# A change to a kernel

A Trainium2 kernel in raw Bass. Each change is traced through the code before it is run; then its result is given, and at the end why.

## The inputs

From the reference program:

~~~python
D_MODEL = 1024
BATCH = 1
SEQ = 1024
DEPTH = 2
GRID_W = 64
CTX_LEN = 256
N_MIXERS = 3
N_MOD = 6
EPS = 1e-6
F32 = jnp.float32
GLA_HEADS = 4
GLA_DK = D_MODEL // 2
GLA_DV = D_MODEL
GLA_HK = GLA_DK // GLA_HEADS
GLA_HV = GLA_DV // GLA_HEADS
GLA_GATE_RANK = 16
GLA_TAU = 16.0
GLA_CHUNK = 64
GLA_IN = 2 * GLA_DK + 2 * GLA_DV
MLA_HEADS = 8
MLA_NOPE = 128
MLA_ROPE = 64
MLA_QK = MLA_NOPE + MLA_ROPE
MLA_V = 128
MLA_Q_RANK = 256
MLA_KV_RANK = 128
MLA_IN = MLA_Q_RANK + MLA_KV_RANK + MLA_ROPE
MLA_QBLOCK = 128
ROPE_THETA = 10000.0
SSM_INNER = 2 * D_MODEL
SSM_HEADDIM = 64
SSM_HEADS = SSM_INNER // SSM_HEADDIM
SSM_STATE = 128
SSM_GROUPS = 4
SSM_CONV = 3
SSM_CHUNK = 64
SSM_BC = SSM_GROUPS * SSM_STATE
SSM_XBC = SSM_INNER + 2 * SSM_BC
SSM_IN = SSM_INNER + SSM_XBC + 2 * SSM_HEADS
FFN_HIDDEN = 2816
FFN_CONV = 3
N_GLA = len(range(0, DEPTH, N_MIXERS))
N_MLA = len(range(1, DEPTH, N_MIXERS))
N_SSM = len(range(2, DEPTH, N_MIXERS))
~~~

The reference program's inputs, by name, type and shape:

~~~text
x: float32 [1, 1024, 1024]
c: float32 [1, 1024]
ctx: float32 [1, 256, 1024]
c_ctx: float32 [1024]
ada_w: float32 [2, 1024, 6144]
ada_b: float32 [2, 6144]
norm_mix_w: float32 [2, 1024]
norm_ffn_w: float32 [2, 1024]
ffn_w_up: float32 [2, 1024, 5632]
ffn_conv_w: float32 [2, 3, 5632]
ffn_conv_b: float32 [2, 5632]
ffn_w_down: float32 [2, 2816, 1024]
gla_w_in: float32 [1, 1024, 3072]
gla_w_g1: float32 [1, 2, 1024, 16]
gla_w_g2: float32 [1, 2, 16, 512]
gla_b_g: float32 [1, 2, 512]
gla_norm_w: float32 [1, 256]
gla_w_out: float32 [1, 1024, 1024]
mla_w_in: float32 [1, 1024, 448]
mla_q_a_norm: float32 [1, 256]
mla_w_uq: float32 [1, 256, 1536]
mla_kv_a_norm: float32 [1, 128]
mla_w_ukv: float32 [1, 128, 2048]
mla_q_norm: float32 [1, 192]
mla_k_norm: float32 [1, 192]
mla_w_out: float32 [1, 1024, 1024]
ssm_w_in: float32 [0, 1024, 5184]
ssm_conv_w: float32 [0, 3, 3072]
ssm_conv_b: float32 [0, 3072]
ssm_dt_bias: float32 [0, 2, 32]
ssm_a_log: float32 [0, 2, 32]
ssm_d: float32 [0, 32]
ssm_norm_w: float32 [0, 2048]
ssm_w_out: float32 [0, 2048, 1024]
~~~

## The kernel

This version passes the check below. Parts that the changes do not touch are left out, as marked.

~~~python
from contextlib import ExitStack, contextmanager
import numpy as np
import concourse.bass as bass
from concourse import mybir
F32 = mybir.dt.float32
F32R = mybir.dt.float32r
ACT = mybir.ActivationFunctionType
ALU = mybir.AluOpType
AX = mybir.AxisListType
P = 128
D = 1024
KD = D // P
CTX, SEQ = 256, 1024
T = CTX + SEQ
NT = T // P
EPS = 1e-6
BANK = 512
# ... lines 18 to 33 left out
def lead(groups):
    return BANK - groups[0][1]
def split_passes(w_hi, w_lo, x_hi, x_lo):
    return ((w_hi, x_hi), (w_hi, x_lo), (w_lo, x_hi))
class Chip:
    def __init__(self, nc, ctx):
        self.nc, self.ctx, self.n = nc, ctx, 0
        self.stage_sems = []
        self.ps = ctx.enter_context(nc.psum_tensor("ps", [P, 8, BANK], F32))
        self.psf = self.ps[:, :, :].rearrange("p b n -> p (b n)")
        self.total = self.at("squares_total", 218, [P, T])
    def at(self, name, kb, shape, dt=F32):
# ... lines 46 to 60 left out
def modulation(c, cT_d, adaw_d, adab_d, normw_d, ones_d, x, x_d, total):
# ... lines 62 to 65 left out
    c.ident = c.at("ident", 18.5, [P, P])
# ... lines 67 to 71 left out
    row = c.at("row", 64, [2, R, BANK])
    cond_hi = c.at("cond_hi", 63.25, [P, KD, 2], F32R)
    cond_lo = c.at("cond_lo", 63.5, [P, KD, 2], F32R)
    w = c.at("adaw", 70, [P, R, KD, BANK])
    w_hi = c.at("adaw_hi", 118, [P, R, KD, BANK], F32R)
    w_lo = c.at("adaw_lo", 166, [P, R, KD, BANK], F32R)
# ... lines 78 to 80 left out
    sq = c.at("x_sq", 214, [P, BANK])
# ... lines 82 to 84 left out
    with c.stage() as block:
        @block.sync
        def _(sp):
            for dst, src in ((cond[:, :, :], cT_d), (bias[:, :], adab_d), (c.normw[:, :, :], normw_d),
                             (c.ones[:, :], ones_d[0]), (c.ident[:, :], ones_d[1])):
# ... lines 90 to 135 left out
        def _(pe):
# ... lines 137 to 148 left out
            def turn(i, s):
                pe.wait_ge(row_copied, i * R + s + 1)
                pe.nop(nofuse=True)
                for j in range(4):
                    mm = pe.transpose(c.ps[:, 3 + s, 2 * j:2 * j + 2],
                                      row[:, s, j * P:(j + 1) * P], c.ident[0:2, 0:2])
# ... lines 155 to 199 left out
def normalise(c, block, layer, which, x, h_hi, h_lo, kb, first, seqs, total=None):
# ... lines 201 to 217 left out
    def _(act):
# ... lines 219 to 224 left out
        act.activation(total[:, span], c.psf[:, pad:pad + n], ACT.Ln, scale=1.0 / D,
# ... lines 226 to 266 left out
    def _(pe):
        if summing:
            pe.wait_ge(added, KD)
        for t, m in groups:
            mm = pe.matmul(c.psf[:, pad + t - first:pad + t - first + m], c.ones[:, :], total[:, t:t + m],
# ... lines 272 to 274 left out
def project(c, block, w_d, tiles, kt, x_hi, x_lo, groups, kb, evacuate, on="scalar", beside=None,
# ... lines 276 to 308 left out
    def _(pe):
        pe.sem_inc(done, 2)
        def product(s, k, at, t, m):
            for a, b in split_passes(w_hi, w_lo, x_hi, x_lo):
                mm = pe.matmul(c.psf[:, at:at + m], a[:, s, k, :], b[:, k, t:t + m],
                               start=(k == 0 and a is w_hi and b is x_hi), stop=(k == kt - 1 and a is w_lo))
            return mm
        if ready is not None:
            pe.wait_ge(split, 4)
            for k in range(kt):
                pe.wait_ge(ready, k + 1)
                for s in range(2):
                    for t, m in groups:
                        mm = product(s, k, 3 * s * BANK + pad + t - groups[0][0], t, m)
                    if k == kt - 1:
                        mm.then_inc(done, 1)
        if tokens is not None:
            turn, finished, value = tokens
            def share(g, work):
                t, m = groups[g]
                for s, k in work:
                    mm = product(s, k, 3 * s * BANK + pad + t, t, m)
# ... lines 331 to 346 left out
        with pe.Fori(0 if ready is None and tokens is None else 1, tiles // 2, 1) as i:
            for s in range(2):
                pe.wait_ge(split, i * 2 + s + 3)
                pe.wait_ge(read, i * 2 + s + 1)
                for t, m in groups:
                    for k in range(kt):
                        mm = product(s, k, 3 * s * BANK + pad + t - groups[0][0], t, m)
# ... lines 354 to 372 left out
    def _(eng):
        eng.sem_inc(read, 2)
        def tile(i, s):
# ... lines 376 to 378 left out
            evacuate(eng, i * 2 + s, c.psf[:, 3 * s * BANK + pad:3 * s * BANK + pad + n]).then_inc(read, 1)
# ... lines 380 to 404 left out
def gla_low_rank(c, block, wg1_d, h_hi, h_lo, g1, kb, psum_read):
# ... lines 406 to 423 left out
    def _(pe):
        pe.wait_ge(split, 1)
        pe.wait_ge(*psum_read)
        for t, m in ALL:
            for k in range(KD):
                for a, b in split_passes(w_hi, w_lo, h_hi, h_lo):
                    mm = pe.matmul(c.psf[0:64, pad + t:pad + t + m], a[:, k, :], b[:, k, t:t + m],
# ... lines 431 to 434 left out
    def _(act):
        act.wait_ge(done, 1)
        act.wait_ge(ones_set, 1)
        for q in (0, 32):
            act.activation(g1[q:q + RANK, :], c.psf[q:q + RANK, pad:pad + T], ACT.Copy).then_inc(read, 1)
# ... lines 440 to 504 left out
def gla_scan(c, qk, v, o, g1, tree_d, mask_d, w2_d, vr_d):
# ... lines 506 to 532 left out
    E_PS, TREE_PS, O_PS, KS_PS, GATE_PS = 0, 3 * BANK, 5 * BANK, 6 * BANK, 7 * BANK
    def begins(s):
        return isinstance(s, int) and s == 0
# ... lines 536 to 545 left out
    with c.stage() as block:
# ... lines 547 to 569 left out
        def _(pe):
# ... lines 571 to 577 left out
            def gate(s, d):
                q = 32 * d
                pe.wait_ge(g1_copied, s * 2 + (d + 1))
                pe.matmul(c.psf[:, GATE_PS:GATE_PS + BANK], g1s[q:q + RANK + 1, :],
                          w2[q:q + RANK + 1, :], start=True, stop=True).then_inc(gate_done, 1)
            def decay(s, u):
# ... lines 584 to 586 left out
                for n, a in enumerate((lg_hi, lg_lo)):
                    for t in range(0, NBLK * P, BANK):
                        m = min(BANK, NBLK * P - t)
                        mm = pe.matmul(c.psf[:, E_PS + t:E_PS + t + m], a[:, d, h * P:(h + 1) * P],
                                       tree[:, d, t:t + m], start=(n == 0), stop=(n == 1))
                mm.then_inc(e_done, 1)
            def products(s, u, chunk):
# ... lines 594 to 597 left out
                for b in range(LEVELS):
                    pe.matmul(c.psf[:, TREE_PS + b * P:TREE_PS + (b + 1) * P],
                              kd[u % 2][:, b * P:(b + 1) * P], qd[:, u % 2, b * P:(b + 1) * P],
                              start=True, stop=True)
                pe.matmul(c.psf[:, TREE_PS + DIAG * P:TREE_PS + (DIAG + 1) * P],
# ... lines 603 to 606 left out
                pe.transpose(c.psf[:, GATE_PS:GATE_PS + P], kd[u % 2][:, REST * P:NBLK * P],
                             c.ident[:, :]).then_inc(turned, 1)
            def output(s, u, chunk):
# ... lines 610 to 613 left out
                pe.matmul(c.psf[:, O_PS:O_PS + GDV], qs[:, u % 2, :], state[:, u, :],
# ... lines 615 to 617 left out
                pe.matmul(c.psf[:, O_PS:O_PS + GDV], att[:, u % 2, :], vc, start=False,
                          stop=True).then_inc(o_done, 1)
                pe.wait_ge(kt_set, s * U + (u + 1))
                pe.matmul(c.psf[:, KS_PS:KS_PS + GDV], kt[:, u % 2, :], vc, start=True,
# ... lines 622 to 644 left out
        def _(act):
            act.preload_act_table_set("natural_log_exp_and_others")
            def gate_input(s, d, chunk):
                q = 32 * d
                if d or not begins(s):
                    act.wait_ge(gate_done, d if begins(s) else s * 2 + d - 1)
                act.activation(g1s[q:q + 32, :], g1[q:q + 32, bass.ds(chunk[d] * P, P)], ACT.Copy
                               ).then_inc(g1_copied, 1)
            def gate_copy(s, d):
                act.wait_ge(gate_done, s * 2 + (d + 1))
                act.wait_ge(lg_set, s * 2 + d)
                act.activation(x[:, :], c.psf[:, GATE_PS:GATE_PS + BANK], ACT.Copy).then_inc(gate_read, 1)
# ... lines 657 to 661 left out
            def gate_high(s, d):
                act.wait_ge(lg_set, s * 2 + (d + 1))
                if not begins(s):
                    act.wait_ge(e_done, s * U + (d * GH - GH))
                act.activation(lg_hi[:, d, :], lg[:, :], ACT.Copy).then_inc(lgh_set, 1)
            def decay(s, u):
                act.wait_ge(e_done, s * U + (u + 1))
                if not begins(s) or u >= 2:
# ... lines 670 to 672 left out
                act.activation(e[:, u % 2, :], c.psf[:, E_PS:E_PS + NBLK * P], ACT.Exp,
# ... lines 674 to 682 left out
            def body(act, s, chunk, nxt, prev):
                for u in range(U):
                    act.wait_ge(turned, s * U + (u + 3))
                    act.wait_ge(ks_done, s * U + (u + 1))
                    act.activation(kt[:, u % 2, :], c.psf[:, GATE_PS:GATE_PS + P], ACT.Copy
# ... lines 688 to 704 left out
        def _(dve):
# ... lines 706 to 741 left out
            def attention(s, u):
# ... lines 743 to 745 left out
                dve.tensor_tensor(masked[:, :], c.psf[:, TREE_PS:TREE_PS + LB], mask[:, d, :],
# ... lines 747 to 751 left out
            def update(s, u, chunk):
# ... lines 753 to 756 left out
                dve.tensor_tensor(oc, c.psf[:, O_PS:O_PS + GDV].unsqueeze(1), oc, ALU.add
# ... lines 758 to 761 left out
                dve.scalar_tensor_tensor(state[:, u, :], state[:, u, :], fade[:, u % 4:u % 4 + 1],
                                         c.psf[:, KS_PS:KS_PS + GDV], ALU.mult, ALU.add
# ... lines 764 to 795 left out
def gla_finish(c, block, o, y_hi, y_lo, gnorm_d, vr_d):
# ... lines 797 to 873 left out
    def turn(pe, t):
# ... lines 875 to 877 left out
        for half in range(2):
            pe.wait_ge(lo_set, t * 2 + (half + 1))
            for k in range(4):
                at = (4 * half + k) * P
                mm = pe.transpose(c.ps[:, 6 + half, k * P:(k + 1) * P], y[:, t % 2, at:at + P], c.ident[:, :])
            mm.then_inc(turned, 1)
    return turn, lo_set, 2
def ffn(c, block, layer, h_hi, h_lo, resid, groups, seqs, wup_d, conv_d, wdn_d, out_d, ready):
# ... lines 886 to 914 left out
    def u(half):
        return c.psf[:, 3 * half * BANK + pad:3 * half * BANK + pad + n]
# ... lines 917 to 962 left out
    def _(pe):
# ... lines 964 to 973 left out
        def up(half, k, at, t, w):
            for a, b in split_passes(up_hi, up_lo, h_hi, h_lo):
                mm = pe.matmul(c.psf[:, at:at + w], a[:, half, k, :], b[:, k, t:t + w],
# ... lines 977 to 979 left out
        def first_tile():
            pe.wait_ge(up_split, 4)
            for k in range(KD):
                pe.wait_ge(ready, k + 1)
                for half in range(2):
                    for t, w in groups:
                        mm = up(half, k, 3 * half * BANK + pad + t - first, t, w)
                    if k == KD - 1:
                        mm.then_inc(up_done, 1)
        def body(pe, f, s, with_down):
# ... lines 990 to 992 left out
            for half in range(2):
                pe.wait_ge(up_split, f * 2 + (half + 3))
                pe.wait_ge(u_read, f * 2 + (half + 1))
                at = 3 * half * BANK + pad
# ... lines 997 to 1142 left out
            a[f"dn{layer}"], out_d, ready)
KEYS = ((0, 512), (512, 512), (1024, 256))
def mla_latents(c, a, raw, cq_hi, cq_lo, ckv, ckv_hi, ckv_lo, k_pe, pe_sq, rope, norms, half):
    nc = c.nc
    sq = c.at("sq", 21, [P, 4, T])
    total = c.at("total", 41, [P, 2, T])
    rstd = c.at("rstd", 51, [P, 2, T])
    full = c.at("full", 61, [P, 2, T])
    turn = c.at("turn", 71, [P, T])
    fold = c.at("fold", 76, [P, P])
    qa = c.at("qa", 77, [P, 2])
    kva = c.at("kva", 77.25, [P, 1])
    small, squared, summed, logged, rstd_set, full_set, hi_set, lo_set, rotated, folded, copied = c.sems(
        "small", "squared", "summed", "logged", "rstd_set", "full_set", "hi_set", "lo_set", "rotated", "folded",
        "copied")
    A, B = 0, 3 * BANK
    lat = slice(CTX, T)
    with c.stage() as block:
        @block.sync
        def _(sp):
            for dst, src in ((qa[:, :], a["qa"]), (kva[:, :], a["kva"]), (norms[:, 0:2], a["qn"]),
                             (norms[:, 2:4], a["kn"]), (half[:, :], a["eye"][2]), (fold[:, :], a["eye"][3]),
                             (rope[:, :], a["rope"])):
                sp.dma_start(dst, src).then_inc(small, 16)
        @block.scalar
        def _(act):
            for j in range(4):
                act.activation(sq[:, j, :], raw[:, j, :], ACT.Square).then_inc(squared, 1)
            for n, (at, width) in enumerate(((A, Q_RANK), (B, P))):
                act.wait_ge(summed, n + 1)
                act.activation(total[:, n, :], c.psf[:, at:at + T], ACT.Ln, scale=1.0 / width,
                               bias=c.eps[:, :]).then_inc(logged, 1)
            for n in range(2):
                act.wait_ge(logged, n + 1)
                act.activation(rstd[:, n, :], total[:, n, :], ACT.Exp, scale=-0.5).then_inc(rstd_set, 1)
            act.wait_ge(summed, 3)
            act.activation(pe_sq[:, :], c.psf[:, A:A + T], ACT.Copy).then_inc(copied, 1)
            act.wait_ge(folded, 1)
            act.activation(k_pe[:, :], c.psf[:, B:B + T], ACT.Copy).then_inc(copied, 1)
        @block.tensor
        def _(pe):
            pe.wait_ge(small, 112)
            def total_of(at, w, tiles):
                for t, m in KEYS:
                    for j in tiles:
                        mm = pe.matmul(c.psf[:, at + t:at + t + m], w[:, :], sq[:, j, t:t + m],
                                       start=(j == tiles[0]), stop=(j == tiles[-1]))
                mm.then_inc(summed, 1)
            pe.wait_ge(squared, 4)
            total_of(A, c.ones, (0, 1))
            total_of(B, c.ones, (2,))
            pe.wait_ge(logged, 1)
            total_of(A, half, (3,))
            pe.wait_ge(logged, 2)
            pe.wait_ge(rotated, 1)
            for t, m in KEYS:
                mm = pe.matmul(c.psf[:, B + t:B + t + m], fold[:, :], turn[:, t:t + m], start=True, stop=True)
            mm.then_inc(folded, 1)
        @block.vector
        def _(dve):
            dve.wait_ge(small, 112)
            dve.scalar_tensor_tensor(turn[:, :], raw[:, 3, :], norms[:, 3:4], rope[:, :], ALU.mult, ALU.mult
                                     ).then_inc(rotated, 1)
            dve.wait_ge(rstd_set, 1)
            for j in range(2):
                dve.scalar_tensor_tensor(full[:, j, lat], raw[:, j, lat], qa[:, j:j + 1], rstd[:, 0, lat],
                                         ALU.mult, ALU.mult).then_inc(full_set, 1)
            dve.wait_ge(rstd_set, 2)
            dve.scalar_tensor_tensor(ckv[:, :], raw[:, 2, :], kva[:, :], rstd[:, 1, :], ALU.mult, ALU.mult
                                     ).then_inc(full_set, 1)
            for j in range(2):
                dve.wait_ge(hi_set, j + 1)
                dve.tensor_tensor(cq_lo[:, j, :], full[:, j, lat], cq_hi[:, j, :].bitcast(F32),
                                  ALU.subtract).then_inc(lo_set, 1)
            dve.wait_ge(hi_set, 3)
            dve.tensor_tensor(ckv_lo[:, :], ckv[:, :], ckv_hi[:, :].bitcast(F32), ALU.subtract
                              ).then_inc(lo_set, 1)
        @block.gpsimd
        def _(pool):
            for j in range(3):
# ... lines 1223 to 1232 stand in the diff
V_UNITS = (1, 2, 3)
def attention(c, a, cq_hi, cq_lo, ckv, ckv_hi, ckv_lo, k_pe, pe_sq, rope, norms, o2):
    nc = c.nc
    QT = SEQ // P
    q_hi = c.at("q_hi", 53, [P, 2, SEQ], F32R)
    q_lo = c.at("q_lo", 61, [P, 2, SEQ], F32R)
    k_hi = c.at("k_hi", 69, [P, 2, 2, T], F32R)
    k_lo = c.at("k_lo", 89, [P, 2, 2, T], F32R)
    v_hi = c.at("v_hi", 109, [P, NT, P], F32R)
    v_lo = c.at("v_lo", 114, [P, NT, P], F32R)
    q_turn = c.at("q_turn", 119, [P, BANK])
    wq = c.at("wuq", 137, [P, 2, 2 * P])
    wq_lo = c.at("wuq_lo", 139, [P, 2, 2 * P], F32R)
    pt_hi = c.at("pt_hi", 141, [P, NT, 2 * P], F32R)
    pt_lo = c.at("pt_lo", 151, [P, NT, 2 * P], F32R)
    p = c.at("p", 161, [P, 2, T])
    kf = c.at("k_full", 171, [P, T])
    sq = c.at("k_sq", 176, [P, T])
    q_sq = c.at("q_sq", 176, [P, 2, BANK])
    wkv = c.at("wukv", 206, [P, 2 * P])
    rstd = c.at("rstd", 211, [P, T])
    kp = c.at("k_pe_full", 216, [P, T])
    wq_hi = c.at("wuq_hi", 221, [P, 2, 2 * P], F32R)
    wk_hi = c.at("wuk_hi", 223, [P, P], F32R)
    wk_lo = c.at("wuk_lo", 19.5, [P, P], F32R)
    stats = c.at("stats", 19.25, [P, 6, QT])
    MAX, NEG, SUM, INV, LOG, QR = range(6)
    k_weight = c.at("k_weight", 20.25, [P, 1])
    q_eps = c.at("q_eps", 20.5, [P, 1])
    (wkv_in, wq_in, w_hi_set, w_split, consts_set, piece_done, act_read, dve_read, k_sq_set, k_logged,
     k_rstd_set, k_normed, kp_set, k_hi_set, k_lo_set, q_sq_set, q_added, q_hi_set, q_pe_hi_set, q_lo_set,
     q_rstd_set, v_hi_set) = c.sems(
        "wkv_in", "wq_in", "w_hi_set", "w_split", "consts_set", "piece_done", "act_read", "dve_read", "k_sq_set",
        "k_logged", "k_rstd_set", "k_normed", "kp_set", "k_hi_set", "k_lo_set", "q_sq_set",
        "q_added", "q_hi_set", "q_pe_hi_set", "q_lo_set", "q_rstd_set", "v_hi_set")
# ... lines 1268 to 1279 stand in the diff
    def begins(h):
        return isinstance(h, int) and h == 0
    def heads(eng, body):
        body(0, 0, True)
        with eng.Fori(0, (MH - 2) // 2, 1) as i:
            body(i * 2 + 1, 1, True)
            body(i * 2 + 2, 0, True)
        body(MH - 1, 1, False)
    with c.stage() as block:
        @block.sync
        def _(sp):
            sp.dma_start(wkv[:, :], a["wukv"][0]).then_inc(wkv_in, 16)
            sp.dma_start(wq[:, :, :], a["wuq"][0]).then_inc(wq_in, 16)
            with sp.Fori(0, MH - 1, 1) as h:
                sp.wait_ge(piece_done, h * NP + NP)
                sp.wait_ge(w_split, h * 2 + 2)
                sp.dma_start(wkv[:, :], a["wukv"][h + 1]).then_inc(wkv_in, 16)
                sp.dma_start(wq[:, :, :], a["wuq"][h + 1]).then_inc(wq_in, 16)
        @block.gpsimd
        def _(pool):
            with pool.Fori(0, MH // 2, 1) as i:
                for slot in range(2):
                    h = i * 2 + slot
                    pool.wait_ge(wkv_in, (h + 1) * 16)
                    pool.nop(nofuse=True)
                    pool.tensor_scalar(wk_hi[:, :], wkv[:, 0:P], 1.0, 1.0, ALU.mult, ALU.mult
                                       ).then_inc(w_hi_set, 1)
                    pool.wait_ge(w_hi_set, h * 2 + 1)
                    pool.tensor_tensor(wk_lo[:, :], wkv[:, 0:P], wk_hi[:, :].bitcast(F32), ALU.subtract
                                       ).then_inc(w_split, 1)
                    pool.wait_ge(wq_in, (h + 1) * 16)
                    pool.nop(nofuse=True)
                    pool.tensor_scalar(wq_hi[:, :, :], wq[:, :, :], 1.0, 1.0, ALU.mult, ALU.mult
                                       ).then_inc(w_hi_set, 1)
                    pool.wait_ge(w_hi_set, h * 2 + 2)
                    pool.tensor_tensor(wq_lo[:, :, :], wq[:, :, :], wq_hi[:, :, :].bitcast(F32),
                                       ALU.subtract).then_inc(w_split, 1)
                    for g, (t, m) in enumerate(KEYS):
                        pool.wait_ge(act_read, h * NA + (g + 1))
                        pool.tensor_tensor(sq[:, t:t + m], kf[:, t:t + m], kf[:, t:t + m], ALU.mult
                                           ).then_inc(k_sq_set, 1)
                    pool.wait_ge(k_rstd_set, h + 1)
                    pool.wait_ge(k_lo_set, h * 2 + 1)
                    pool.tensor_tensor(kp[:, :], k_pe[:, :], rstd[:, :], ALU.mult).then_inc(kp_set, 1)
                    pool.wait_ge(kp_set, h + 1)
                    pool.nop(nofuse=True)
                    pool.tensor_scalar(k_hi[:, slot, 1, :], kp[:, :], 1.0, 1.0, ALU.mult, ALU.mult
                                       ).then_inc(k_hi_set, 1)
                    pool.wait_ge(k_normed, h + 1)
                    pool.nop(nofuse=True)
                    pool.tensor_scalar(k_hi[:, slot, 0, :], kf[:, :], 1.0, 1.0, ALU.mult, ALU.mult
                                       ).then_inc(k_hi_set, 1)
                    for part in range(2):
                        pool.wait_ge(dve_read, h * NV + (5 + 2 * part))
                        pool.nop(nofuse=True)
                        pool.tensor_scalar(q_hi[:, 1, part * BANK:(part + 1) * BANK], q_turn[:, :], 1.0, 1.0,
                                           ALU.mult, ALU.mult).then_inc(q_pe_hi_set, 1)
                        pool.wait_ge(q_sq_set, h * 4 + (2 * part + 2))
                        pool.tensor_tensor(q_sq[0:ROPE, 0, :], q_sq[0:ROPE, 0, :], q_sq[0:ROPE, 1, :],
                                           ALU.add).then_inc(q_added, 1)
        @block.tensor
        def _(pe):
            def piece(h, step, part, slot):
                n = number(step, part)
                if n:
                    if READ_BY_ACT[n - 1]:
                        pe.wait_ge(act_read, h * NA + sum(READ_BY_ACT[:n]))
                    else:
                        pe.wait_ge(dve_read, h * NV + (n - sum(READ_BY_ACT[:n])))
                elif not begins(h):
                    pe.wait_ge(dve_read, h * NV)
                if step == "k":
                    pe.wait_ge(w_split, h * 2 + 1)
                    t, m = KEYS[part]
                    for j, (ww, xx) in enumerate(split_passes(wk_hi, wk_lo, ckv_hi, ckv_lo)):
                        mm = pe.matmul(work[:, 0:m], ww[:, :], xx[:, t:t + m], start=(j == 0), stop=(j == 2))
                elif step == "k_sum":
                    pe.wait_ge(k_sq_set, h * 3 + (part + 1))
                    t, m = KEYS[part]
                    mm = pe.matmul(work[:, 0:m], c.ones[:, :], sq[:, t:t + m], start=True, stop=True)
                elif step in ("q", "q_pe"):
                    pe.wait_ge(w_split, h * 2 + 2)
                    at = P if step == "q_pe" else 0
                    for k in range(2):
                        for ww, xx in split_passes(wq_hi, wq_lo, cq_hi, cq_lo):
                            mm = pe.matmul(work, ww[:, k, at:at + P], xx[:, k, part * BANK:(part + 1) * BANK],
                                           start=(k == 0 and ww is wq_hi and xx is cq_hi),
                                           stop=(k == 1 and ww is wq_lo))
                elif step == "q_sum":
                    pe.wait_ge(q_added, h * 2 + (part + 1))
                    for t in range(4):
                        mm = pe.matmul(work[:, t:t + 1], q_sq[:, 0, t * P:(t + 1) * P], c.ones[:, 0:1],
                                       start=True, stop=True)
                else:
                    k0, w = UNITS[part]
                    for k in range(w):
                        mm = pe.matmul(work[:, k * P:(k + 1) * P], ckv[:, (k0 + k) * P:(k0 + k + 1) * P],
                                       wkv[:, P:2 * P], start=True, stop=True)
                mm.then_inc(piece_done, 1)
            def scores(h, t, g, slot):
                if g == 0:
                    if t >= 2 or not begins(h):
                        pe.wait_ge(p_set, h * QT + (t - 1))
                    if t % 4 == 0:
                        pe.wait_ge(q_lo_set, h * 2 + (t // 4 + 1))
                    if t == 0:
                        pe.wait_ge(k_lo_set, h * 2 + 3)
                if g == 2 and t % 2 == 0:
                    if t or not begins(h):
                        pe.wait_ge(o_set, h * PAIRS + t // 2)
                k0, w = KEYS[g]
                at = S_PS[t % 2] + k0
                n = 0
                for part in range(2):
                    for qq, kk in split_passes(q_hi, q_lo, k_hi, k_lo):
                        mm = pe.matmul(c.psf[:, at:at + w], qq[:, part, t * P:(t + 1) * P],
                                       kk[:, slot, part, k0:k0 + w], start=(n == 0), stop=(n == 5))
                        n += 1
                if g == 2:
                    mm.then_inc(s_done, 1)
            def turn_p(h, t, n):
# ... lines 1401 to 1409 stand in the diff
                pe.wait_ge(ptl_set, h * (QT * NU) + ((pair + 1) * 2 * NU + 1))
                pe.wait_ge(o_set, h * PAIRS + (pair + 1))
                if pair == 0:
                    pe.wait_ge(dve_read, h * NV + NV)
                for k in range(NT):
                    for vv, pp in split_passes(v_hi, v_lo, pt_hi, pt_lo):
                        mm = pe.matmul(c.psf[:, O_PS:O_PS + 2 * P], vv[:, k, :], pp[:, k, :],
                                       start=(k == 0 and vv is v_hi and pp is pt_hi),
                                       stop=(k == NT - 1 and vv is v_lo))
                mm.then_inc(pv_done, 1)
            def body(h, slot, follows):
                for t in range(QT):
                    for g in range(NU):
                        unit = t * NU + g
                        if g == 0 and t % 2 == 0:
                            if t:
                                values(h, t // 2 - 1)
                            elif not begins(h):
                                values(h - 1, PAIRS - 1)
                        turn_p(h, t, g)
                        if unit in V_UNITS:
                            piece(h, "v", V_UNITS.index(unit), slot)
                        if follows:
                            for step, part in PREPARE.get(unit, ()):
                                if (step, part) in PIECES:
                                    piece(h + 1, step, part, 1 - slot)
                        if t + 2 < QT:
                            scores(h, t + 2, g, slot)
                        elif follows:
                            scores(h + 1, t + 2 - QT, g, 1 - slot)
                if not follows:
                    values(h, PAIRS - 1)
            for steps in PREPARE.values():
                for step, part in steps:
                    if (step, part) in PIECES:
                        piece(0, step, part, 0)
            for t in range(2):
                for g in range(NU):
                    scores(0, t, g, 0)
            heads(pe, body)
        @block.scalar
        def _(act):
            act.preload_act_table_set("natural_log_exp_and_others")
            act.sem_inc(o_set, 1)
            def prepare(h, step, part):
                half = slice(part * BANK, (part + 1) * BANK)
                if (step, part) in PIECES:
                    act.wait_ge(piece_done, h * NP + (number(step, part) + 1))
                if step == "k":
                    if part == 0:
                        act.wait_ge(k_lo_set, h * 2 + 1)
                    t, m = KEYS[part]
                    act.activation(kf[:, t:t + m], work[:, 0:m], ACT.Copy).then_inc(act_read, 1)
                elif step == "k_log":
                    act.wait_ge(dve_read, h * NV + 3)
                    act.activation(rstd[:, :], rstd[:, :], ACT.Ln, scale=1.0 / QK_W, bias=c.eps[:, :]
                                   ).then_inc(k_logged, 1)
                elif step == "k_rstd":
                    act.wait_ge(k_logged, h + 1)
                    act.activation(rstd[:, :], rstd[:, :], ACT.Exp, scale=-0.5).then_inc(k_rstd_set, 1)
                elif step == "q":
                    act.activation(q_sq[:, 0, :], work, ACT.Square).then_inc(q_sq_set, 1)
                    act.activation(q_hi[:, 0, half], work, ACT.Copy).then_inc(q_hi_set, 1)
                elif step == "q_pe":
                    act.activation(q_sq[:, 1, :], work, ACT.Square).then_inc(q_sq_set, 1)
                elif step == "q_sum":
                    at = slice(4 * part, 4 * part + 4)
                    act.activation(stats[:, LOG, at], work[:, 0:4], ACT.Ln, bias=q_eps[:, :]
                                   ).then_inc(act_read, 1)
                    act.wait_ge(act_read, h * NA + (4 + part))
                    act.activation(stats[:, QR, at], stats[:, LOG, at], ACT.Exp, scale=-0.5
                                   ).then_inc(q_rstd_set, 1)
            def exponential(h, t):
                act.wait_ge(neg_set, h * QT + (t + 1))
                if t >= 2 or not begins(h):
                    act.wait_ge(turned, h * (QT * NU) + (t - 1) * NU)
                act.activation(p[:, t % 2, :], c.psf[:, S_PS[t % 2]:S_PS[t % 2] + T], ACT.Exp,
                               scale=stats[:, QR, t:t + 1], bias=stats[:, NEG, t:t + 1],
                               accum_out=stats[:, SUM, t:t + 1]).then_inc(p_set, 1)
            def out(h, pair):
                act.wait_ge(pv_done, h * PAIRS + (pair + 1))
                act.activation(o2[:, bass.ds(h, 1), pair * 2 * P:(pair + 1) * 2 * P],
                               c.psf[:, O_PS:O_PS + 2 * P].unsqueeze(1), ACT.Copy).then_inc(o_set, 1)
            def body(h, slot, follows):
                for t in range(QT):
                    for n, (k0, w) in enumerate(UNITS):
                        unit = t * NU + n
                        act.wait_ge(turned, h * (QT * NU) + (t * NU + n + 1))
                        if t % 2 == 0 and n == 0:
                            if t:
                                out(h, t // 2 - 1)
# ... lines 1501 to 1507 stand in the diff
                                exponential(h, t + 1)
                            elif follows:
                                exponential(h + 1, 0)
                        if unit in V_UNITS:
                            part = V_UNITS.index(unit)
                            k0, w = UNITS[part]
                            act.wait_ge(piece_done, h * NP + (number("v", part) + 1))
                            act.activation(v_hi[:, k0:k0 + w, :],
                                           work[:, 0:w * P].rearrange("p (k t) -> p k t", t=P), ACT.Copy
                                           ).then_inc(v_hi_set, 1)
                        if follows:
                            for step, part in PREPARE.get(unit, ()):
                                prepare(h + 1, step, part)
                if not follows:
                    out(h, PAIRS - 1)
            act.wait_ge(consts_set, 2)
            for steps in PREPARE.values():
                for step, part in steps:
                    prepare(0, step, part)
            exponential(0, 0)
            heads(act, body)
        @block.vector
        def _(dve):
            dve.sem_inc(ptl_set, 1)
            dve.sem_inc(k_lo_set, 1)
            dve.memset(q_eps[:, :], QK_W * EPS).then_inc(consts_set, 1)
            dve.tensor_tensor(k_weight[:, :], norms[:, 0:1], norms[:, 2:3], ALU.mult).then_inc(consts_set, 1)
            def prepare(h, step, part, slot):
                half = slice(part * BANK, (part + 1) * BANK)
                if step == "k_sum":
                    t, m = KEYS[part]
                    dve.wait_ge(piece_done, h * NP + (number(step, part) + 1))
                    if part == 0 and not begins(h):
                        dve.wait_ge(kp_set, h)
                    dve.tensor_tensor(rstd[:, t:t + m], work[:, 0:m], pe_sq[:, t:t + m], ALU.add
                                      ).then_inc(dve_read, 1)
                elif step == "k_norm":
                    dve.wait_ge(k_rstd_set, h + 1)
                    dve.scalar_tensor_tensor(kf[:, :], kf[:, :], k_weight[:, :], rstd[:, :], ALU.mult, ALU.mult
                                             ).then_inc(k_normed, 1)
                elif step == "k_low":
                    dve.wait_ge(k_hi_set, h * 2 + (2 - part))
                    dve.tensor_tensor(k_lo[:, slot, part, :], (kf, kp)[part][:, :],
                                      k_hi[:, slot, part, :].bitcast(F32), ALU.subtract
                                      ).then_inc(k_lo_set, 1)
                elif step == "q":
                    dve.wait_ge(q_hi_set, h * 2 + (part + 1))
                    dve.tensor_tensor(q_lo[:, 0, half], work, q_hi[:, 0, half].bitcast(F32), ALU.subtract
                                      ).then_inc(dve_read, 1)
                elif step == "q_pe":
                    dve.wait_ge(q_sq_set, h * 4 + (2 * part + 2))
                    if part or not begins(h):
                        dve.wait_ge(q_lo_set, h * 2 + part)
                    dve.scalar_tensor_tensor(q_turn[:, :], work, norms[:, 1:2],
                                             rope[:, CTX + part * BANK:CTX + (part + 1) * BANK],
                                             ALU.mult, ALU.mult).then_inc(dve_read, 1)
                elif step == "q_pe_low":
                    dve.wait_ge(q_pe_hi_set, h * 2 + (part + 1))
                    dve.tensor_tensor(q_lo[:, 1, half], q_turn[:, :], q_hi[:, 1, half].bitcast(F32),
                                      ALU.subtract).then_inc(q_lo_set, 1)
            def largest(h, t):
                dve.wait_ge(s_done, h * QT + (t + 1))
                dve.tensor_reduce(stats[:, MAX, t:t + 1], c.psf[:, S_PS[t % 2]:S_PS[t % 2] + T], AX.X,
                                  ALU.max).then_inc(max_set, 1)
                dve.wait_ge(max_set, h * QT + (t + 1))
                if t % 4 == 0:
                    dve.wait_ge(q_rstd_set, h * 2 + (t // 4 + 1))
                dve.tensor_scalar(stats[:, NEG, t:t + 1], stats[:, MAX, t:t + 1], -1.0,
                                  stats[:, QR, t:t + 1], ALU.mult, ALU.mult).then_inc(neg_set, 1)
            def normal(h, t):
                dve.wait_ge(p_set, h * QT + (t + 1))
                dve.reciprocal(stats[:, INV, t:t + 1], stats[:, SUM, t:t + 1]).then_inc(inv_set, 1)
                dve.wait_ge(inv_set, h * QT + (t + 1))
                dve.tensor_scalar(p[:, t % 2, :], p[:, t % 2, :], stats[:, INV, t:t + 1], None, ALU.mult
                                  ).then_inc(normed, 1)
            def body(h, slot, follows):
                for t in range(QT):
                    for n, (k0, w) in enumerate(UNITS):
                        unit = t * NU + n
                        at = slice(t % 2 * P, t % 2 * P + P)
                        if n == 0:
                            if t + 1 < QT:
                                largest(h, t + 1)
                            elif follows:
# ... lines 1592 to 1598 stand in the diff
                            part = V_UNITS.index(unit)
                            k1, w1 = UNITS[part]
                            dve.wait_ge(v_hi_set, h * NU + (part + 1))
                            dve.tensor_tensor(v_lo[:, k1:k1 + w1, :],
                                              work[:, 0:w1 * P].rearrange("p (k t) -> p k t", t=P),
                                              v_hi[:, k1:k1 + w1, :].bitcast(F32), ALU.subtract
                                              ).then_inc(dve_read, 1)
                        if n == 1:
                            if t + 1 < QT:
                                normal(h, t + 1)
                            elif follows:
                                normal(h + 1, 0)
                        if follows:
                            for step, part in PREPARE.get(unit, ()):
                                prepare(h + 1, step, part, 1 - slot)
            for steps in PREPARE.values():
                for step, part in steps:
                    prepare(0, step, part, 0)
            largest(0, 0)
            normal(0, 0)
            heads(dve, body)
def mla_layer(c, a, resid):
    h_hi = c.at("h1_hi", 21, [P, KD, T], F32R)
    h_lo = c.at("h1_lo", 61, [P, KD, T], F32R)
    raw = c.at("latents", 101, [P, 4, T])
    def keep(act, m, ps):
        return act.activation(raw[:, bass.ds(m, 1), :], ps.unsqueeze(1), ACT.Copy)
    with c.stage() as block:
        ready = normalise(c, block, 1, 0, resid, h_hi, h_lo, 101, 0, BOTH_SEQ)
        project(c, block, a["win"], 4, KD, h_hi, h_lo, ALL, 191, keep,
                beside=(a["spill"], resid[:, :, CTX:T]), ready=ready)
    cq_hi = c.at("cq_hi", 121, [P, 2, SEQ], F32R)
    cq_lo = c.at("cq_lo", 129, [P, 2, SEQ], F32R)
    ckv = c.at("ckv", 181, [P, T])
    ckv_hi = c.at("ckv_hi", 186, [P, T], F32R)
    ckv_lo = c.at("ckv_lo", 191, [P, T], F32R)
    k_pe = c.at("k_pe", 196, [P, T])
    pe_sq = c.at("pe_sq", 201, [P, T])
    rope = c.at("rope", 206, [P, T])
    half = c.at("half", 137, [P, P])
    norms = c.at("qk_norms", 20, [P, 4])
    mla_latents(c, a, raw, cq_hi, cq_lo, ckv, ckv_hi, ckv_lo, k_pe, pe_sq, rope, norms, half)
    o2 = c.at("o2", 21, [P, MH, SEQ])
    attention(c, a, cq_hi, cq_lo, ckv, ckv_hi, ckv_lo, k_pe, pe_sq, rope, norms, o2)
    y_hi = c.at("y1_hi", 53, [P, KD, T], F32R)
    y_lo = c.at("y1_lo", 93, [P, KD, T], F32R)
    with c.stage() as block:
        ready = split_outputs(c, block, o2, y_hi, y_lo)
        add_projection(c, block, a["wmo"], y_hi, y_lo, resid, LATENT, LATENT_SEQ, 1, 181,
                       (resid[:, :, CTX:T], a["spill"]), c.total, ready)
def split_outputs(c, block, o2, y_hi, y_lo):
    hi_set, lo_set = c.sems("y_hi_set", "y_lo_set")
    @block.scalar
    def _(act):
        for k in range(MH):
            act.activation(y_hi[:, k, CTX:T], o2[:, k, :], ACT.Copy).then_inc(hi_set, 1)
    @block.vector
    def _(dve):
        for k in range(MH):
            dve.wait_ge(hi_set, k + 1)
            dve.tensor_tensor(y_lo[:, k, CTX:T], o2[:, k, :], y_hi[:, k, CTX:T].bitcast(F32), ALU.subtract
                              ).then_inc(lo_set, 1)
    return lo_set
def build(nc, a, out):
    with ExitStack() as ctx:
        c = Chip(nc, ctx)
        x0 = c.at("x0", 21, [P, KD, T])
        modulation(c, a["cT"], a["adaw"], a["adab"], a["normw"], a["eye"], x0, a["xT"], c.total)
        resid = gla_layer(c, a, x0)
        ffn_layer(c, a, 0, resid, 0)
        mla_layer(c, a, resid)
        ffn_layer(c, a, 1, resid, CTX, out)
def tree_constants():
    t = np.arange(P)
    tree = np.zeros((2, P, NBLK, P), np.float32)
    mask = np.zeros((2, P, CUM, P), np.float32)
    for level in range(LEVELS):
        size = P >> level
        middle = t // size * size + size // 2 - 1
        low, high = np.minimum(t, middle), np.maximum(t, middle)
# ... lines 1679 to 1691 left out
    at = np.arange(SEQ)
# ... lines 1693 to 1708 left out
def lay_out(i):
# ... lines 1710 to 1714 left out
    a["adaw"] = np.concatenate([tiles_of(i["ada_w"][n], BANK) for n in range(2)])
# ... lines 1716 to 1772 left out
~~~

## The check

Each version is built for the chip and then run in the instruction-level simulator with its race detector on. The run must end, and the outputs must be finite and agree with the reference within bounds. A version can fail by a data race, a semaphore race, a deadlock, NaN or inf, wrong values, a read of memory that it has not written, or a refusal by the build. The simulator fills memory that was never written with NaN and refuses most reads of bytes that still belong to an earlier tile.

## Change 1, to the kernel above

~~~diff
--- before.py
+++ after.py
@@ -1223,10 +1223,10 @@
                 pool.wait_ge(full_set, j + 1)
                 dst, src = (cq_hi[:, j, :], full[:, j, lat]) if j < 2 else (ckv_hi[:, :], ckv[:, :])
                 pool.tensor_scalar(dst, src, 1.0, 1.0, ALU.mult, ALU.mult).then_inc(hi_set, 1)
-PREPARE = {5: (("k", 0),), 7: (("k", 1),), 8: (("k", 2),), 9: (("k_sum", 0),), 10: (("k_sum", 1),),
-           11: (("k_sum", 2),), 12: (("k_log", 0),), 13: (("k_rstd", 0), ("q", 0)),
-           14: (("k_norm", 0), ("q_pe", 0)), 15: (("k_low", 1), ("q_pe_low", 0)), 16: (("k_low", 0), ("q_sum", 0)),
-           19: (("q", 1),), 20: (("q_pe", 1),), 21: (("q_pe_low", 1),), 22: (("q_sum", 1),)}
+PREPARE = {4: (("k", 0),), 6: (("k", 1),), 8: (("k", 2),), 9: (("k_sum", 0),), 10: (("k_sum", 1),),
+           11: (("k_sum", 2),), 12: (("k_log", 0),), 13: (("k_rstd", 0), ("q", 0)), 14: (("k_norm", 0),),
+           15: (("k_low", 1), ("q_pe", 0)), 16: (("k_low", 0), ("q_pe_low", 0)), 17: (("q_sum", 0),),
+           18: (("q", 1),), 20: (("q_pe", 1),), 21: (("q_pe_low", 1),), 23: (("q_sum", 1),)}
 PIECES = (("k", 0), ("k", 1), ("k", 2), ("k_sum", 0), ("k_sum", 1), ("k_sum", 2), ("q", 0), ("q_pe", 0),
           ("q_sum", 0), ("q", 1), ("q_pe", 1), ("q_sum", 1), ("v", 0), ("v", 1), ("v", 2))
 READ_BY_ACT = [step in ("k", "q_sum") for step, _ in PIECES]
@@ -1268,12 +1268,14 @@
     (s_done, max_set, neg_set, p_set, inv_set, normed, turned, pth_set, ptl_set, pv_done, o_set) = c.sems(
         "s_done", "max_set", "neg_set", "p_set", "inv_set", "normed", "turned", "pth_set", "ptl_set",
         "pv_done", "o_set")
-    UNITS = ((0, 4), (4, 4), (8, 2))
+    UNITS = ((0, 4), (4, 2), (6, 4))
     NU = len(UNITS)
     PAIRS = QT // 2
     NP = len(PIECES)
     NA, NV = sum(READ_BY_ACT), NP - sum(READ_BY_ACT)
-    S_PS, O_PS, T_PS, W_PS = (0, 3 * BANK), 2 * BANK + 256, 6 * BANK, 7 * BANK
+    S_PS, O_PS, W_PS = (0, 3 * BANK), 2 * BANK + 256, 7 * BANK
+    T_PS = (6 * BANK, 5 * BANK + 256, 6 * BANK)
+    T_BEHIND = (1, 3, 2)
     work = c.psf[:, W_PS:W_PS + BANK]
     def number(step, part):
         return PIECES.index((step, part))
@@ -1401,9 +1403,10 @@
                 k0, w = UNITS[n]
                 if n == 0:
                     pe.wait_ge(normed, h * QT + (t + 1))
-                pe.wait_ge(ptl_set, h * (QT * NU) + (t * NU + n + 1))
+                if not begins(h) or t * NU + n >= T_BEHIND[n]:
+                    pe.wait_ge(ptl_set, h * (QT * NU) + (t * NU + n + 2 - T_BEHIND[n]))
                 for k in range(w):
-                    mm = pe.transpose(c.psf[:, T_PS + k * P:T_PS + (k + 1) * P],
+                    mm = pe.transpose(c.psf[:, T_PS[n] + k * P:T_PS[n] + (k + 1) * P],
                                       p[:, t % 2, (k0 + k) * P:(k0 + k + 1) * P], c.ident[:, :])
                 mm.then_inc(turned, 1)
             def values(h, pair):
@@ -1501,7 +1504,7 @@
                             elif not begins(h):
                                 out(h - 1, PAIRS - 1)
                         act.activation(pt_hi[:, k0:k0 + w, t % 2 * P:t % 2 * P + P],
-                                       c.psf[:, T_PS:T_PS + w * P].rearrange("p (k t) -> p k t", t=P),
+                                       c.psf[:, T_PS[n]:T_PS[n] + w * P].rearrange("p (k t) -> p k t", t=P),
                                        ACT.Copy).then_inc(pth_set, 1)
                         if n == 0:
                             if t + 1 < QT:
@@ -1592,7 +1595,7 @@
                                 largest(h + 1, 0)
                         dve.wait_ge(pth_set, h * (QT * NU) + (t * NU + n + 1))
                         dve.tensor_tensor(pt_lo[:, k0:k0 + w, at],
-                                          c.psf[:, T_PS:T_PS + w * P].rearrange("p (k t) -> p k t", t=P),
+                                          c.psf[:, T_PS[n]:T_PS[n] + w * P].rearrange("p (k t) -> p k t", t=P),
                                           pt_hi[:, k0:k0 + w, at].bitcast(F32), ALU.subtract
                                           ).then_inc(ptl_set, 1)
                         if unit in V_UNITS:
~~~

### Trace

1. The diff, hunk by hunk.
- Hunk 1: `PREPARE` moves the prepare steps to other unit numbers. It touches `work` (bank 7) and the order of steps on PE, ACT and DVE. `PIECES` is unchanged.
- Hunk 2: `UNITS` becomes widths 4, 2, 4. `T_PS` becomes a tuple (3072, 2816, 3072). `T_BEHIND = (1, 3, 2)` is new.
- Hunk 3: `turn_p` waits on `ptl_set` at `t*3+n+2-T_BEHIND[n]`, skips the wait early in head 0, and writes at `T_PS[n]`.
- Hunk 4: ACT's copy into `pt_hi` reads `T_PS[n]`.
- Hunk 5: DVE's subtract into `pt_lo` reads `T_PS[n]`.

2. PSUM map, in fp32 columns, 512 per bank.
- `S_PS[0]`: 0..1279, banks 0, 1 and half of 2. `O_PS`: 1280..1535, the rest of bank 2.
- `S_PS[1]`: 1536..2815, banks 3, 4 and columns 2560..2815 of bank 5.
- `T_PS[1]` = 5·512+256 = 2816, width 2·128, so 2816..3071, the upper half of bank 5.
- `T_PS[0]` and `T_PS[2]`: 3072..3583, bank 6. Each output fits one bank.

No bytes overlap, but bank 5 now holds odd-tile scores and the n=1 transposes. The Trainium skill, "PSUM — Partial Sum Buffer", states that two engines on one bank and quadrant at once collide, at disjoint columns too, reads against reads included. All these accesses span 128 partitions.

3. The new `ptl_set` waits. The seed is `dve.sem_inc(ptl_set, 1)`, so after DVE finishes unit U the value is U+2.
- n=0, U=3t: wait U+1, unit U-1 done. That is the n=2 unit, the last reader of bank 6.
- n=2: wait U, unit U-2 done. That is n=0 of the same t, the last reader of bank 6.
- n=1: wait U-1, unit U-3 done, the last reader of 2816..3071.
- Head 0: unit 0 (0<1) and unit 1 (1<3) skip and have no earlier reader; unit 2 waits 2, unit 0 done. Head 1, unit 1: 24+0 = 24, unit 22 of head 0.

DVE's `wait_ge(pth_set, ...)` puts ACT's read before each increment, so the transposed bytes themselves are reused in order.

4. Bank 5, the users. PE writes it in `scores(h, t odd, g=2)` (`at = 1536+1024 = 2560`) and in `turn_p(h, t, 1)`. ACT reads it in `exponential(h, t odd)` (1536..2815) and in the n=1 copy. DVE reads it in `largest(h, t odd)` and in the n=1 subtract. Does something order each pair?

5. Head 0, t=0. PE order: the prelude ends with `scores(0, 1, 2)`, then `turn_p(0,0,0)`, `scores(0,2,0)`, `turn_p(0,0,1)`.
- `turn_p(0,0,0)` waits `normed >= 1`, no `ptl_set`.
- `scores(0,2,0)` waits `p_set >= 0*8 + (2-1) = 1`, which is `exponential(0,0)`. `t % 4` is 2, so nothing more.
- `turn_p(0,0,1)`: `t*NU+n = 1 < T_BEHIND[1] = 3` and `begins(h)`, so no wait. It writes 2816..3071.

DVE order: `largest(0,0)`, `normal(0,0)` (increments `normed` to 1), then at unit 0 `largest(0, 1)`, which waits `s_done >= 2` and reduces `c.psf[:, 1536:2816]`. PE's last word from DVE is `normed = 1`, raised before `largest(0,1)`. No wait on `max_set` or `neg_set` stands on PE. So the transposes into bank 5 are unordered against DVE's read of bank 5. They are also close in time: after `normal(0,0)` DVE starts a reduce of 1280 elements at one per cycle, about 1.3 µs, while PE has only four transposes and six matmuls before unit 1.

6. The same unit on ACT. At n=0 ACT copies unit 0 and then runs `exponential(0, 1)`, with waits `neg_set >= 2` and, since t=1 and `begins(h)`, no `turned` wait. It reads 1536..2815. PE's `turn_p(0,0,1)` knows only `p_set >= 1`. This second pair on bank 5 is also unordered. In the old version unit 1 wrote bank 6, and the old wait `ptl_set >= 2` put it behind `largest(0,1)` as well.

7. A middle trip, t=2, U=7. The wait is `ptl_set >= 6`, unit 4 done; `turn_p(h,2,0)` waited 7, unit 5 done. `largest(h,3)` sits on DVE at unit 6, after both. `scores(h,4,0)` waits `p_set >= 3`, `exponential(h,2)`. So `largest(h,3)` and `exponential(h,3)` are again unordered with the write. `exponential(h,3)` waits `turned >= (3-1)*3 = 6`, units 0..5 only, which does not cover unit 7. Every even t repeats this, up to t=6 of the last head.

8. Odd t. At t=1, PE runs `turn_p(h,1,1)` (U=4), `turn_p(h,1,2)` (U=5), then `scores(h,3,2)` into 2560..2815. The U=5 wait is `ptl_set >= 5`, unit 3 done, where the old wait was 6, unit 4 done. The waits in `scores` at g=2 apply to even t only. ACT's and DVE's reads of unit 4 at 2816..3071 are therefore unordered with this matmul into bank 5, a third pair.

9. Does the looser wait deadlock? Each new value is at most the old one, so no cycle comes from it. `PREPARE` keeps the piece order k0, k1, k2, k_sum0..2, q0, q_pe0, q_sum0, q1, q_pe1, q_sum1, equal to `PIECES`, so `number`-based counts hold. The first step is at unit 4, after `V_UNITS` 1..3, so ("k",0) of h+1 waiting `dve_read >= (h+1)*NV` follows the v reads. The last move, ("q_sum",1) to unit 23: it waits `dve_read` for q_pe1 (unit 20) and `q_added`; `largest(h+1, 4)` needs its `q_rstd_set` much later. `scores(h+1,0,0)` at unit 18 needs `q_lo_set` and `k_lo_set`, raised at units 15 and 16. `largest(h+1,0)` at unit 21 needs q_sum0, done at 17.

10. ("q",1) moves to unit 18 and rewrites `q_hi[:, 0, 512:1024]`. Its last reader is `scores(h,7,2)` at unit 17. ACT waits `piece_done` for the q1 matmuls, issued later on PE, and matmuls complete in program order by the skill's "TensorE: Matmul & The Clock Gate". ("q",0) at 13 follows `scores(h,3,2)` at unit 5. Both hold.

11. The v pieces use `UNITS[part]`: 0..3, 4..5, 6..9, covering NT=10, with at most 4·128 = 512 columns of `work`. `pt_hi` and `pt_lo` get the same ten tiles before `values`, which waits `ptl_set >= (pair+1)*6+1`, units through 6·pair+5. Shapes and operand kinds stay legal: one PSUM input on DVE, fp32 transposes inside one bank.

12. Weighing. Values, counts and build rules show no fault. The fault met first is in head 0, unit 1: PE transposes into bank 5 while nothing orders them with `largest(0,1)` on DVE or `exponential(0,1)` on ACT, both reading bank 5. The missing order is structural and recurs at every tile. The columns are disjoint, so the version survives only if the check tracks bytes and not banks; the check counts a PSUM bank conflict as a data race. The forecast is a data race on bank 5.

Verdict before the run: it fails with a data race (chance of passing: 22 in 100).

### Result

The version failed with a data race.

~~~text
PsumBankConflict: PSUM bank conflict (core 0): PE WRITE(ps) and the earlier DVE READ(ps) both use PSUM bank 5, partitions 0-31, and nothing orders them: the earlier instruction is DVE instruction #1633 and engine PE is only synchronized with DVE instructions through #1632.
Prior Instruction I-12786 : DVE TensorReduce wait:S[s_done_327]>=2 out=[dt.float32@stats_302_9554_set+1:[[48, 128], [1, 1]]] in=[dt.float32@ps_set+1536:[[4096, 128], [1, 1280]]] op=AluOpType.max axis=AxisListType.X  update:S[max_set_328]++1
Current Instruction I-9851 :  PE Matmult out=[dt.float32@ps_set+2816:[[4096, 128], [1, 128]]] in=[dt.float32@ident_6_54_set:[[128, 128], [1, 128]], dt.float32@p_292_9544_set+512:[[2560, 128], [1, 128]]] start_tensor_calc=True stop_tensor_calc=True is_transpose=True tile_size=(128, 128) tile_position=(0, 0) 
~~~

## Trying a fix

Step 5 found this: the `TensorReduce` from 1536, waiting `s_done` 2, is `largest(0, 1)`, DVE #1633; the `Matmult` at 2816 is `turn_p(0, 0, 1)`, with PE synchronized only through #1632. Even-tile transposes must follow `exponential(h, t + 1)`; step 8's odd `scores` must follow the middle unit's reads.

~~~diff
--- before.py
+++ after.py
@@ -1387,4 +1387,6 @@
                     if t == 0:
                         pe.wait_ge(k_lo_set, h * 2 + 3)
+                if g == 2 and t % 2 == 1 and (t >= 2 or not begins(h)):
+                    pe.wait_ge(ptl_set, h * (QT * NU) + (t - 1) * NU)
                 if g == 2 and t % 2 == 0:
                     if t or not begins(h):
@@ -1404,4 +1406,6 @@
                 if n == 0:
                     pe.wait_ge(normed, h * QT + (t + 1))
+                if n == 1 and t % 2 == 0:
+                    pe.wait_ge(p_set, h * QT + (t + 2))
                 if not begins(h) or t * NU + n >= T_BEHIND[n]:
                     pe.wait_ge(ptl_set, h * (QT * NU) + (t * NU + n + 2 - T_BEHIND[n]))
~~~

`p_set` at `h * QT + (t + 2)` follows `exponential(h, t + 1)`, which itself waited for `largest`. Both need only scores and transposes that PE issued earlier, so no cycle appears. For odd `scores`, `(t - 1) * NU` counts the seed and the last middle unit; at the head boundary it gives 24, unit 22. The transposes keep their two areas and looser waits elsewhere. The remaining risk is an order that the moved `PREPARE` steps lost. Chance of passing: 85 in 100.

The patched version passed the check.

The run confirms that the two waits pass together; neither was run alone, nor was the patched version on a chip. The patch cures the fault, giving up overlap of even-tile middle transposes with the next tile's score reads. "Even-tile transposes" is too wide: the n=0 ones use bank 6, and this wait would deadlock them. "Both need only scores and transposes" is false: ACT's `out` also waits for `values`, issued earlier.

## Why change 1 failed

The rule that decides the case is in the Trainium skill, "PSUM — Partial Sum Buffer": two engines may not use one bank and quadrant at once, even at disjoint columns. On a chip an overlap raises `PSUM_COLLISION` and colliding reads mostly return wrong data (not run). Before the change this transpose wrote bank 6, away from the scores, and waited `ptl_set >= 2`, raised after the reduce.

The trace in hindsight. Step 5 decided it, and the result settles step 12's doubt: between two engines in PSUM the check goes by bank and quadrant, not by bytes. Steps 6, 7 and 8 named further bank 5 pairs; the first run stopped before it could report them. Step 12's "recurs at every tile" is too wide: the missing order of the transposes against the score reads belongs to even tiles, as step 7 says. Step 8's pair belongs to odd tiles, and at t=3, in every head but the last, the `dve_read` wait of piece ("k_sum", 2) at unit 11 already orders it. The patched version orders them too: its `p_set` wait serves steps 5 to 7, its `ptl_set` wait step 8. Step 9 took the place of `largest(h+1,0)` and step 11 the value NT=10 from printed lines; nothing decisive rested on left-out lines.

To carry over. When a change moves a PSUM output into the free half of a bank that another tensor already uses, list every engine's access to that whole bank and find an order through semaphores for each cross-engine pair that shares a quadrant. A wait that covers only the last reader of the same columns, or is skipped on the first trips, does not order the others.
